# A change to a kernel

A Trainium2 kernel in raw Bass. Each change is traced through the code before it is run; then its result is given, and at the end why.

## The inputs

From the reference program:

~~~python
D_MODEL = 2048
BATCH = 1
SEQ = 256
DEPTH = 1
MIX_WIDTH = D_MODEL
ATTN_WIDTH = MIX_WIDTH // 2
LRU_WIDTH = MIX_WIDTH - ATTN_WIDTH
HEAD_DIM = 64
N_Q_HEADS = ATTN_WIDTH // HEAD_DIM
N_KV_HEADS = 4
Q_PER_KV = N_Q_HEADS // N_KV_HEADS
WINDOW = 128
BLOCK = 128
ROPE_THETA = 10000.0
LRU_BLOCK = 64
N_LRU_BLOCKS = LRU_WIDTH // LRU_BLOCK
CONV_WIDTH = 4
CONV_PAD_LEFT = 2
CONV_PAD_RIGHT = CONV_WIDTH - 1 - CONV_PAD_LEFT
LRU_C = 8.0
PEER_HEADS = 8
PEER_QDIM = 256
PEER_HALF = PEER_QDIM // 2
N_KEYS = 128
N_EXPERTS = N_KEYS * N_KEYS
PEER_TOPK = 16
PEER_CHUNK = 128
EPS = 1e-6
NEG = -1e30
Q_COLS = N_Q_HEADS * HEAD_DIM
KV_COLS = N_KV_HEADS * HEAD_DIM
IN_COLS = Q_COLS + 2 * KV_COLS + 2 * LRU_WIDTH
DEPTH_2 = 2
N_A_LAYERS = DEPTH_2 // 2
N_B_LAYERS = DEPTH_2 - N_A_LAYERS
SSD_EXPAND = 2
SSD_D_INNER = SSD_EXPAND * D_MODEL
SSD_HEAD_DIM = 64
SSD_N_HEADS = SSD_D_INNER // SSD_HEAD_DIM
SSD_N_GROUPS = 8
SSD_HEADS_PER_GROUP = SSD_N_HEADS // SSD_N_GROUPS
def setup_inputs(seed=0):
    out = dict(first_inputs(seed))
    for name, value in second_inputs(seed + 1).items():
        if name != "x":
            out[name + "_2"] = value
    return out
def setup_inputs(seed=0):
    import zlib
    import numpy as np
    out = dict(_drawn_inputs(seed))
    spreads = {}
    factors = {'sink': 8.0,
     'fwd_ba': 8.0,
     'fwd_bx': 8.0,
     'bwd_ba': 8.0,
     'bwd_bx': 8.0,
     'g_attn_out': 4.927,
     'g_lru_out': 5.356,
     'g_ffn': 8.0,
     'ada_b_2': 6.647,
     'ln_g_2': 3.938,
     'ln_b_2': 4.016,
     'a_conv_b_2': 8.0,
     'a_D_2': 8.0,
     'a_norm_g_2': 8.0}
    for name, (base, spread) in spreads.items():
        noise = np.random.default_rng([zlib.crc32(name.encode()), seed]).standard_normal(out[name].shape)
        drawn = base * np.exp(spread * noise) if base else spread * noise
        out[name] = __import__('jax').numpy.asarray(drawn.astype(out[name].dtype))
    for name, factor in factors.items():
        out[name] = (out[name] * factor).astype(out[name].dtype)
    return out
~~~

## The kernel

This version passes the check below. Parts that the changes do not touch are left out, as marked.

~~~python
from contextlib import ExitStack
import numpy as np
import concourse.bass as bass
from concourse import mybir
ALU = mybir.AluOpType
ACT = mybir.ActivationFunctionType
AX = mybir.AxisListType
F32 = mybir.dt.float32
F32R = mybir.dt.float32r
BF16 = mybir.dt.bfloat16
U32 = mybir.dt.uint32
ds = bass.ds
P = 128
S = 256
TT = S // P
D = 2048
KC = D // P
TILE = 1024
# ... lines 19 to 30 left out
EB = NK // QUARTERS
ADA = 512
# ... lines 33 to 70 left out
FIRST_BODY = {}
BODIES = 0
for _name, _n in STREAM:
    FIRST_BODY[_name] = BODIES
# ... lines 75 to 90 left out
        self.eng, self.sem, self.n = eng, sem, 0
# ... lines 92 to 111 left out
def build(nc, a, out):
    ctx = ExitStack()
    with ctx:
# ... lines 115 to 119 left out
        def sem(name):
            if name not in names:
                names[name] = ctx.enter_context(nc.semaphore(name))
            return names[name]
        PS = psum("PS", [P, 8, 512])
        X = sb("X", [P, TT, D])
# ... lines 126 to 151 left out
        stat = sb("stat", [P, 16])
# ... lines 153 to 234 left out
        xbc = sb("xbc", [P, BC, S], F32, ssd)
# ... lines 236 to 278 left out
        ada_k = sb("ada_k", [P, 3, ADA], F32, segments)
        ada_acc_k = sb("ada_acc_k", [P, 3, ADA], F32, segments)
# ... lines 281 to 295 left out
        hi_done, lo_done, tile_used = sem("hi_done"), sem("lo_done"), sem("tile_used")
# ... lines 297 to 301 left out
        ACT_BLOCKS = {"gate": 0, "w_pq": 8, "up0": 24, "up1": 56, "up2": 88, "up3": 120, "z": 152, "k2": 184, "q2": 208}
# ... lines 303 to 342 left out
        def tile_source(name, j, u, half=0):
# ... lines 344 to 349 left out
        def _(sp):
            sp.dma_start(X[:, 0, :], a["x"][:, 0, :]).then_inc(x_loaded[0], 16)
            sp.dma_start(pc[:, :], a["pc"]).then_inc(params_loaded, 16)
            sp.dma_start(X[:, 1, :], a["x"][:, 1, :]).then_inc(x_loaded[1], 16)
# ... lines 354 to 384 left out
            for n, (tt, columns) in enumerate(((0, slice(0, TILE)), (0, slice(TILE, D)), (1, slice(0, TILE)),
                                               (1, slice(TILE, TILE + 512)), (1, slice(TILE + 512, D)))):
                sp.wait_ge(sem("out_ready"), n + 1)
                sp.dma_start(out[:, tt, columns], X[:, tt, columns]).then_inc(sem("stored"), 16)
            sp.wait_ge(sem("stored"), 80)
        @block.gpsimd
        def _(pool):
# ... lines 392 to 400 left out
            def low(body, u):
                pool.wait_ge(hi_done, 4 * body + u + 1)
                pool.tensor_tensor(w_lo[:, u, :], raw[:, u, :], w_hi[:, u, :].bitcast(F32), ALU.subtract)\
                    .then_inc(lo_done, 1)
# ... lines 405 to 418 left out
            def ada_tile(stage, segment, k, q, slot, buffer):
                pool.wait_ge(sem(f"ada_used{slot}"), k + (ADA_LOADS[stage, slot] + 1))
                pool.dma_start(buffer[:, slot, :], a["ada_w"][3 * k + (48 * segment + q)])\
                    .then_inc(sem(f"ada_loaded{slot}"), 16)
# ... lines 423 to 425 left out
            for quarter in range(1, QUARTERS):
# ... lines 427 to 429 left out
                down = f"down{quarter - 1 if quarter < 3 else 3}"
# ... lines 431 to 433 left out
            pool.dma_start(row[:, :], a["rows"][0].partition_broadcast(P)).then_inc(sem("rows_loaded"), 16)
# ... lines 435 to 461 left out
            for r in range(2):
                pool.dma_start(a_rows[:, r, :], a["rows"][1 + r].partition_broadcast(P)).then_inc(sem("rows_loaded"), 16)
            pool.dma_start(cd[:, :], a["cd"]).then_inc(sem("distances_loaded"), 16)
            with pool.Fori(0, 16) as k:
                ada_tiles("kv2", k, ada_k)
# ... lines 467 to 473 left out
        def _(pe):
# ... lines 475 to 507 left out
            def channel_blocks(name, free, before):
                with pe.Fori(0, NB[name]) as j:
                    for b in range(2):
                        pe.wait_ge(free, 2 * j + before + b + 1)
# ... lines 512 to 528 left out
            def turned_pair(name, rows):
                n = TURNS[name]
                def turn_chunk(c):
                    if c % 4 == 0:
                        pe.wait_ge(sem("rows_scaled"), 4 * n + c // 4 - 3)
                        pe.wait_ge(sem("rows_scaled_too"), 4 * n + c // 4 - 3)
                    if c >= 6:
                        pe.wait_ge(xt_lo_done, KC * n + c - 5)
                    for tt in range(TT):
                        last = pe.transpose(turned_at(name, c)[:, tt * P:tt * P + P], rows[:, tt, c * P:c * P + P], ident)
                    last.then_inc(xt_turned, 1)
                def chunk_products(c):
# ... lines 541 to 545 left out
                    for b in range(2):
                        u = 2 * b + h
                        last = wide_pair(PAIR_BANKS[name][b], w_hi[:, u, w], w_lo[:, u, w], c)
                        if b == 0 and c % 8 == 7:
# ... lines 550 to 561 stand in the diff
                start = 2
                for end, work in between:
                    if end > start:
                        with pe.Fori(start, end) as j:
                            for b in range(2):
                                pe.wait_ge(free, 2 * j + before + b + 1)
# ... lines 568 to 570 left out
                with pe.Fori(start, NB[name]) as j:
                    for b in range(2):
                        pe.wait_ge(free, 2 * j + before + b + 1)
# ... lines 574 to 599 left out
            def first_turn():
                for c in range(KC):
                    if c >= 8:
                        pe.wait_ge(xt_lo_done, c - 7)
                    for tt in range(TT):
                        last = pe.matmul(PS[:, c % 8, tt * P:tt * P + P], X[:, tt, c * P:c * P + P], diag[:, tt, :],
# ... lines 606 to 706 left out
            def recurrent_sum():
                pe.wait_ge(sem("y_low"), LC)
                pe.wait_ge(sem("lru_squared"), 1)
# ... lines 710 to 722 stand in the diff
                                  skip_group_check=True)
                        pe.matmul(o, y_lo[:, m, t_], w_hi[:, t % 4, c], start=False, stop=False,
                                  skip_group_check=True)
                        last = pe.matmul(o, y_hi[:, m, t_], w_lo[:, t % 4, c], start=False, stop=m == 15,
                                         skip_group_check=True)
                return last
# ... lines 729 to 738 left out
            for t in range(30):
                if t == 16:
                    pe.wait_ge(sem("lru_root"), 1)
                out_tile(t).then_inc(tile_used, 1)
                if t == 4:
# ... lines 744 to 751 stand in the diff
            turned_pair("w_pq", x_rows)
            pe.wait_ge(act_free, 2 + ACT_BLOCKS["w_pq"])
# ... lines 754 to 801 left out
            def up_stage(quarter, n_before):
# ... lines 803 to 813 left out
                if quarter > 1:
                    pe.wait_ge(sem("peer_added"), 2 * quarter - 2)
# ... lines 816 to 828 stand in the diff
                                  skip_group_check=True)
                        pe.matmul(o, st(st_lo, st2_lo, u)[:, t], w_hi[:, u, c], start=False, stop=False,
                                  skip_group_check=True)
                        last = pe.matmul(o, st(st_hi, st2_hi, u)[:, t], w_lo[:, u, c], start=False, stop=stop,
                                         skip_group_check=True)
                return last
            def down_stage(quarter, n_before, spreading, sums):
                down = f"down{quarter}"
# ... lines 837 to 839 left out
                def body(j, half, **at_end):
                    for u in range(4):
# ... lines 842 to 844 left out
                        down_tile(down, j, u, half).then_inc(tile_used, 1)
                def first_body(half):
                    for u in range(4):
                        last_block = None
                        if half == 0 and u == 0 and quarter < 3:
                            last_block = 2 + ACT_BLOCKS[f"up{quarter + 1}"] + EB
                        down_tile(down, 8 * half, u, half, start=u == 0, last_block=last_block).then_inc(tile_used, 1)
# ... lines 852 to 862 left out
                for u in range(4):
                    if spreading and u < 2:
                        spread_parts(14 + u, n_before, u, 4 + 2 * u)
                    down_tile(down, 7, u, 0, stop=u == 3).then_inc(tile_used, 1)
# ... lines 867 to 875 left out
                for u in range(4 if quarter < 3 else 2):
                    if spreading and u % 2 == 0:
                        spread_parts(30 + u // 2, n_before, u // 2, u)
                    down_tile(down, 15, u, 1, stop=u == 3).then_inc(tile_used, 1)
# ... lines 880 to 887 stand in the diff
            down_stage(1, 0, False, 2)
# ... lines 889 to 895 stand in the diff
                step_product()
# ... lines 897 to 934 left out
            def y_pair(b):
# ... lines 936 to 942 left out
                for rows, k, m in heads:
                    pe.matmul(PS[rows, 5 + b % 2, 0:S], xd[:, g % 2, 0, k:k + 64], ex[:, m, 0:S], start=True, stop=False,
                              skip_group_check=True)
                for rows, k, m in heads:
                    pe.matmul(PS[rows, 5 + b % 2, P:S], xd[:, g % 2, 1, k:k + 64], ex[:, m, S:S + P],
# ... lines 948 to 1015 left out
            norm_tile(63, (0,)).then_inc(sem("first_rows"), 1)
# ... lines 1017 to 1020 left out
            wide_blocks("k2", sem("halves_added"), WIDE["k2"])
            ada_sum("a_out", 3, ada_acc_a)
            pe.wait_ge(sem("halves_added"), 2 + WIDE["k2"] + 24)
# ... lines 1024 to 1047 left out
            def head_scores(h, groups):
# ... lines 1049 to 1054 left out
                pe.wait_ge(act_free, 2 + ACT_BLOCKS["q2"] + 3 * h + groups[-1] + 1)
# ... lines 1056 to 1101 left out
            def out_tile(i, rows=range(TT)):
                part, pair = OUT_TILES[i]
                pe.wait_ge(lo_done, 4 * FIRST_BODY["b_out"] + i + 1)
                pe.wait_ge(sem("o_low"), 2 * pair + 2)
                for k in range(2):
                    chunk = 2 * pair + k
                    for tt in rows:
                        o, t, c = PS[:, 2 * part + tt, :], slice(tt * P, tt * P + P), slice(k * 512, k * 512 + 512)
                        pe.matmul(o, o_hi[:, chunk, t], w_hi[:, i % 4, c], start=chunk == 0, stop=False,
                                  skip_group_check=True)
                        pe.matmul(o, o_lo[:, chunk, t], w_hi[:, i % 4, c], start=False, stop=False,
                                  skip_group_check=True)
                        last = pe.matmul(o, o_hi[:, chunk, t], w_lo[:, i % 4, c], start=False, stop=chunk == DH - 1,
                                         skip_group_check=True)
                return last
            pe.wait_ge(act_free, 2 + ACT_BLOCKS["q2"] + 24)
            for i in range(14):
                if i == 3:
                    pe.wait_ge(sem("dist_added"), DH)
                out_tile(i).then_inc(tile_used, 1)
# ... lines 1122 to 1127 left out
            out_tile(14, (0,))
            out_tile(15, (0,)).then_inc(sem("first_rows"), 1)
            out_tile(14, (1,)).then_inc(tile_used, 1)
            out_tile(15, (1,)).then_inc(tile_used, 1)
        @block.scalar
        def _(act):
            def high(body, u, first=False):
                act.wait_ge(raw_loaded[u], 16 * (body + 1))
                if not first:
                    act.wait_ge(tile_used, 4 * body + u - 3)
                act.activation(w_hi[:, u, :], raw[:, u, :], ACT.Copy).then_inc(hi_done, 1)
            def half_out(name, i, b, bank=None):
                act.wait_ge(sem("halves_added"), i + (WIDE[name] + 1))
# ... lines 1141 to 1150 stand in the diff
                        if u % 2 == 1:
                            act.wait_ge(tile_used, 4 * (j + FIRST_BODY[name]) + u + 1)
                            half_out(name, 2 * j + u // 2, u // 2).then_inc(sem("half_out"), 1)
                            act.sem_inc(act_free, 1)
                        high(j + FIRST_BODY[name] + 1, u)
            def bodies(name, evac=None, start=0, n=None, last=False):
                n = NB[name] if n is None else n
                with act.Fori(start, start + n) as j:
                    for u in range(4):
                        if not last:
                            high(j + FIRST_BODY[name] + 1, u)
# ... lines 1162 to 1164 left out
            def first_turned(ahead):
                for c in range(KC):
                    ahead(c)
# ... lines 1168 to 1170 left out
            def scaled_rows(name, rows, c):
                for piece in ROWS_AT.get(c, ()):
                    columns = slice(piece * 512, piece * 512 + 512)
                    act.activation(rows[:, 0, columns], X[:, 0, columns], ACT.Copy, scale=stat[:, 12:13])\
                        .then_inc(sem("rows_scaled"), 1)
            def high_ahead(name, c):
                if c == 14:
                    high(FIRST_BODY[name] + 1, 0)
            def balanced(name, scale, bias, ahead):
                n = TURNS[name]
                for c in range(KC):
                    ahead(c)
# ... lines 1183 to 1192 left out
            def first_root():
                act.activation(stat[:, 10:11], stat[:, 11:12], ACT.Sqrt)
# ... lines 1195 to 1197 left out
            for tt in range(TT):
                act.wait_ge(x_loaded[tt], 16)
                act.activation(PS[:, 0:4, :].rearrange("p b n -> p (b n)"), X[:, tt, :], ACT.Square,
                               accum_out=stat[:, tt:tt + 1]).then_inc(sem("x_squared"), 1)
                act.wait_ge(sem("x_squared"), tt + 1)
            act.wait_ge(params_loaded, 16)
            root(stat[:, 2:4], stat[:, 0:2], 1.0 / D, "eps").then_inc(sem("rms_root"), 1)
            def first_high(c):
                if c % 4 == 2:
                    high(0, c // 4, first=True)
# ... lines 1208 to 1269 left out
            def probs(n):
# ... lines 1271 to 1274 left out
                for i in range(4):
                    last = act.activation(pr[:, i, :], sc[:, i, :], ACT.Exp, bias=sm[:, n, 0, i:i + 1],
                                          accum_out=sm[:, n, 2, i:i + 1])
# ... lines 1278 to 1284 left out
            def row_squares(tt):
                act.wait_ge(sem("attn_out"), 4 * tt + 4)
                act.activation(y_scrap, yn[:, tt, :], ACT.Square, accum_out=stat[:, tt:tt + 1])\
# ... lines 1288 to 1311 left out
            root(stat[:, 2:4], stat[:, 0:2], 1.0 / QC, "eps").then_inc(sem("rms_root"), 1)
# ... lines 1313 to 1323 left out
            def half_squares(tt, half, before=0):
                act.wait_ge(sem("x_half"), before + 2 * half + tt + 1)
# ... lines 1326 to 1331 stand in the diff
                    act.wait_ge(sem("y_mixed"), 1)
                    act.activation(rr[:, 1, :, :], convT[:, :, :], ACT.Square).then_inc(sem("lru_squared"), 1)
# ... lines 1334 to 1338 left out
                if t in (20, 21):
# ... lines 1340 to 1352 stand in the diff
                               scale=pc[:, PC["g_ffn"] + c:PC["g_ffn"] + c + 1]).then_inc(xt_hi_done, 1)
# ... lines 1354 to 1357 left out
            for tt in range(TT):
                for u in (2 * tt, 2 * tt + 1):
                    high(FIRST_BODY["up0"] + 1, u)
# ... lines 1361 to 1379 left out
            def up_stage(quarter):
# ... lines 1381 to 1384 left out
                if quarter > 1:
                    act.wait_ge(stage_lo_done, CHUNKS[f"down{quarter - 2}"] + 2 * EB)
                with act.Fori(0, 15) as j:
                    for u in range(4):
                        high(j + (f + 1), u)
                        if u % 2 == 1:
                            gelu(2 * j + u // 2, u // 2, j + f)
                high(f + 16, 0)
                high(f + 16, 1)
# ... lines 1394 to 1397 left out
                high(f + 16, 2)
                high(f + 16, 3)
                gelu(31, 1, f + 15)
            def down_stage(quarter, more=False):
                f = FIRST_BODY[f"down{quarter}"]
                def body(j, first_chunk):
                    for u in range(4):
                        high(j + (f + 1), u)
# ... lines 1406 to 1408 left out
                body(7, 0)
# ... lines 1410 to 1416 stand in the diff
                for u in range(4 if quarter < 3 else 2):
                    high(f + 16, u)
# ... lines 1419 to 1425 left out
            down_stage(1)
# ... lines 1427 to 1443 stand in the diff
            def silu(i, b):
# ... lines 1445 to 1447 left out
            def convolved_body(j, ahead=None, banks=(0, 1)):
                for u in range(4):
                    if u % 2 == 1:
                        act.wait_ge(tile_used, 4 * j + (4 * FIRST_BODY["xbc"] + u + 1))
                        half_out("xbc", 2 * j + u // 2, u // 2, banks[u // 2]).then_inc(sem("half_out"), 1)
                    if banks == (0, 1) or u:
                        high(j + (FIRST_BODY["xbc"] + 1), u)
                    if ahead and u == 3:
                        ahead()
# ... lines 1457 to 1475 left out
            act.activation(stat[0:SHEADS, 12:13], pc[0:SHEADS, PC["a_log"]:PC["a_log"] + 1], ACT.Exp)\
# ... lines 1477 to 1495 left out
            def squares(g, chunks, gated):
                act.wait_ge(sem("y_gated"), gated)
                return act.activation(sq[:, chunks, :], xbc[:, 4 * g + chunks.start:4 * g + chunks.stop, :], ACT.Square)
# ... lines 1499 to 1542 left out
            root(stat[:, 6:8], a_moments[:, :, 1], 1.0, "ln_eps").then_inc(sem("ln_root"), 1)
# ... lines 1544 to 1583 left out
            def head_exp(h):
                act.wait_ge(sem("head_max"), h + 1)
                act.activation(sc2[:, 0:384], sc2[:, 0:384], ACT.Exp, bias=sm2[:, h % 2, 2:3],
                               accum_out=sm2[:, h % 2, 4:5])
                act.activation(sc2[:, 384:1152], sc2[:, 384:1152], ACT.Exp, bias=sm2[:, h % 2, 3:4],
                               accum_out=sm2[:, h % 2, 5:6]).then_inc(sem("head_exp"), 1)
# ... lines 1590 to 1621 left out
            root(stat[:, 6:8], moments[:, :, 1], 1.0, "ln_eps").then_inc(sem("ln_root"), 1)
        @block.vector
        def _(dve):
            link = Chain(dve, dve_link)
            def low(body, u):
                dve.wait_ge(hi_done, 4 * body + u + 1)
                dve.tensor_tensor(w_lo[:, u, :], raw[:, u, :], w_hi[:, u, :].bitcast(F32), ALU.subtract)\
                    .then_inc(lo_done, 1)
# ... lines 1630 to 1680 left out
            def row_scales(n):
                dve.wait_ge(sem("rms_root"), n + 2)
                dve.reciprocal(stat[:, 12:14], stat[:, 2:4]).then_inc(sem("rstd_done"), 1)
# ... lines 1684 to 1717 left out
            dve.memset(stat[:, 11:12], 1.0).then_inc(sem("root_operand"), 1)
# ... lines 1719 to 1791 left out
            def maxima(n):
# ... lines 1793 to 1803 left out
                link(dve.tensor_reduce(sm[:, n, 0, :], sc[:, :, :], AX.X, ALU.max))
# ... lines 1805 to 1842 left out
                dve.tensor_tensor(y_lo[:, LC + c, :], convT[:, c, :], y_hi[:, LC + c, :].bitcast(F32), ALU.subtract)\
                    .then_inc(sem("y_low"), 1)
# ... lines 1845 to 1850 stand in the diff
                low(f + t // 4, t % 4)
                if t == 4:
# ... lines 1853 to 1859 left out
                if t in (17, 18):
                    if t == 17:
                        dve.wait_ge(tile_used, 4 * FIRST_BODY["w_out"] + 16)
# ... lines 1863 to 1888 stand in the diff
            bodies("w_pq", queries, 1, NB["w_pq"] - 1)
# ... lines 1890 to 1935 left out
            for h in range(2):
# ... lines 1937 to 1939 left out
                link(dve.tensor_reduce(slots[:, h, :, :], match, AX.X, ALU.add))
            dve.wait_ge(sem("pick_exp"), 1)
            link(dve.tensor_reduce(rsum[:, :], pick[:, :, :], AX.X, ALU.add))
# ... lines 1943 to 1953 left out
            for slot in range(3):
                dve.sem_inc(sem(f"ada_used{slot}"), 1)
# ... lines 1956 to 1973 left out
            def apply_parts(n, n_before, quarter, b, bank):
# ... lines 1975 to 1978 left out
                dve.tensor_reduce(gate_sum[:, b, :, :], parts, AX.X, ALU.add).then_inc(sem("gates_summed"), 1)
                dve.wait_ge(sem("gates_summed"), n + (n_before + 1))
                dve.tensor_tensor(x, x, gate_sum[:, b, :, :], ALU.mult).then_inc(sem("gates_applied"), 1)
            def ada_product(stage, k, slot, buffer, acc):
                n = ADA_LOADS[stage, slot]
                dve.wait_ge(sem(f"ada_loaded{slot}"), 16 * k + 16 * (n + 1))
                dve.wait_ge(sem(f"ada_used{slot}"), k + (n + 1))
                dve.scalar_tensor_tensor(acc[:, slot, :], buffer[:, slot, :], silu_c[:, ds(k, 1)], acc[:, slot, :],
                                         ALU.mult, ALU.add).then_inc(sem(f"ada_used{slot}"), 1)
# ... lines 1988 to 1991 left out
            def up_stage(quarter, n_before, next_spread=None):
                f = FIRST_BODY[f"up{quarter}"]
                down = f"down{quarter - 1}"
                link(dve.memset(acc_up[:, :, :], 0.0))
                def body(j):
                    for u in range(4):
                        low(j + (f + 1), u)
# ... lines 1999 to 2001 left out
                        else:
                            ada_product(f"up{quarter}", j, u // 2, ada, acc_up)
# ... lines 2004 to 2010 left out
                low(f + 16, 0)
                for b in range(2):
                    apply_parts(30 + b, n_before, quarter - 1, b, 2 + 2 * b)
                low(f + 16, 1)
# ... lines 2015 to 2017 left out
                for slot in range(2):
                    ada_product(f"up{quarter}", 15, slot, ada, acc_up)
# ... lines 2020 to 2022 left out
                low(f + 16, 2)
                low(f + 16, 3)
            def stage_hid(quarter, chunk, seq, u):
                dve.wait_ge(stage_hi_done, seq + (CHUNKS[f"down{quarter}"] + 1))
                dve.tensor_tensor(st(st_lo, st2_lo, u), one(hid[quarter % 2], chunk), st(st_hi, st2_hi, u).bitcast(F32),
                                  ALU.subtract).then_inc(stage_lo_done, 1)
            def add_half(quarter, half):
                dve.wait_ge(tile_used, 4 * (FIRST_BODY[f"down{quarter}"] + 8 * half + 8))
                if quarter:
                    dve.wait_ge(sem("peer_added"), 2 * quarter - 1 + half)
# ... lines 2033 to 2039 stand in the diff
                    x = X[:, tt, half * TILE:half * TILE + TILE]
                    last = dve.tensor_tensor(x, x, banks(4 * half + 2 * tt, 2), ALU.add)
                last.then_inc(sem("peer_added"), 1)
            def down_stage(quarter, n_before=0, spreading=False, sums=None, products=True, next_spread=None, more=False):
                f = FIRST_BODY[f"down{quarter}"]
                if products:
                    link(dve.memset(acc_down[:, :, :], 0.0))
                def body(j, first_chunk, half, last_spread=False):
                    for u in range(4):
                        low(j + (f + 1), u)
# ... lines 2050 to 2057 left out
                        if products and u:
                            ada_product(f"down{quarter}", j, u - 1, ada, acc_down)
# ... lines 2060 to 2074 left out
                if spreading:
                    low(f + 16, 0)
# ... lines 2077 to 2079 left out
                for u in range(4 if quarter < 3 else 2):
                    if not (spreading and u == 0):
                        low(f + 16, u)
                    if more:
                        stage_hid(quarter + 1, u, u, u)
                    if products and u:
                        ada_product(f"down{quarter}", 15, u - 1, ada, acc_down)
                    if next_spread and u in (1, 2):
                        key_rows(u - 1, *next_spread, u - 1)
# ... lines 2089 to 2101 stand in the diff
            dve.wait_ge(lo_done, 4 * (FIRST_BODY["up0"] + POOL_BODIES + 1))
            with dve.Fori(POOL_BODIES, NB["up0"]) as j:
                for u in range(4):
                    low(j + (FIRST_BODY["up0"] + 1), u)
# ... lines 2106 to 2109 left out
            down_stage(1, sums=2, next_spread=(2 * EB, 2 * EB))
            up_stage(3, 2 * EB, next_spread=(3 * EB, 3 * EB))
# ... lines 2112 to 2119 stand in the diff
            row_scales(2)
            dve.wait_ge(sem("gain_done"), 1)
            def last_down_work(c):
                scaled_rows("xbc", X, c)
                if c == 5:
                    low(FIRST_BODY["xbc"], 3)
                if c in (10, 12):
                    ada_product("down3", 15, c // 2 - 4, ada, acc_down)
# ... lines 2128 to 2136 left out
                    dve.wait_ge(tile_used, 4 * j + (4 * FIRST_BODY["xbc"] + 2 * b + 2))
# ... lines 2138 to 2142 left out
            def rows_scaled(tt):
# ... lines 2144 to 2147 left out
                dve.tensor_tensor(X[:, tt, :], X[:, tt, :], row[:, :], ALU.mult).then_inc(sem("x3_done"), 1)
# ... lines 2149 to 2161 left out
            link(dve.tensor_scalar(stat[hp, 13:14], stat[hp, 12:13], -1.0, None, ALU.mult))
            convolved_body(3)
            link(dve.tensor_scalar(dtp[:, 0, :], dts[:, 0, :], stat[hp, 13:14], None, ALU.mult))
# ... lines 2165 to 2247 left out
            for n in range(SHEADS):
# ... lines 2249 to 2260 left out
                low(FIRST_BODY["z"] + n // 4 + 1, n % 4)
                if n % 4 and n < 62:
                    ada_product("z", n // 4, n % 4 - 1, ada_z, ada_acc_z)
# ... lines 2264 to 2280 left out
            ada_product("z", 15, 1, ada_z, ada_acc_z)
            ada_product("z", 15, 2, ada_z, ada_acc_z)
# ... lines 2283 to 2288 left out
            A_PARTS = ((0, 1024, 0, 2), (1024, 512, 4, 1), (1536, 512, 6, 1))
            def part_product(part, tt):
# ... lines 2291 to 2297 stand in the diff
            def part_added(part, tt):
                first, n, bank, step = A_PARTS[part]
                x = X[:, tt, first:first + n]
                link(dve.scalar_tensor_tensor(x, x, ALPHA, a_product[:, tt, 0:n], ALU.mult, ALU.add))
            def part_moments(part, tt):
                first, n, bank, step = A_PARTS[part]
                for c in range(first // 512, (first + n) // 512):
                    link.post(dve.bn_stats(a_bn[:, tt, c, :], X[:, tt, c * 512:c * 512 + 512]))
# ... lines 2306 to 2312 left out
            for i in range(4 * NB["a_out"]):
# ... lines 2314 to 2317 left out
                if i < 62:
                    low(f + 1 + i // 4, i % 4)
# ... lines 2320 to 2327 left out
                for _ in range(products_at[i]):
                    ada_product("a_out", products // 3, products % 3, ada_a, ada_acc_a)
# ... lines 2330 to 2341 left out
            link(dve.reciprocal(stat[:, 8:10], stat[:, 6:8]))
            dve.scalar_tensor_tensor(stat[:, 2:4], a_moments[:, :, 0], -1.0, stat[:, 8:10], ALU.mult, ALU.mult)\
                .then_inc(sem("ln_scale"), 1)
            def normed_rows(c):
                for piece in ROWS_AT.get(c, ()):
                    columns = slice(piece * 512, piece * 512 + 512)
                    dve.tensor_scalar(X[:, 1, columns], X[:, 1, columns], stat[:, 9:10], stat[:, 3:4], ALU.mult, ALU.add)\
# ... lines 2349 to 2358 stand in the diff
                dve.wait_ge(sem("rows_scaled"), 12)
                dve.wait_ge(sem("rows_scaled_too"), 12)
                link(dve.tensor_tensor(X[:, tt, :], X[:, tt, :], a_rows[:, 0, :], ALU.mult))
                last = dve.tensor_tensor(X[:, tt, :], X[:, tt, :], a_rows[:, 1, :], ALU.add)
# ... lines 2363 to 2366 left out
            def product_bodies(name, start, end, first_k):
                with dve.Fori(start, end) as j:
                    if name in WIDE:
                        link.loop_from(j, start, 2)
                    for u in range(4):
                        low(j + FIRST_BODY[name] + 1, u)
                        if u % 2 == 1 and name in WIDE:
                            halves_added(name, one(k2T, 2 * j + u // 2), 2 * j + u // 2, u // 2)
                        if u:
                            ada_product("kv2", j + first_k, u - 1, ada_k, ada_acc_k)
# ... lines 2377 to 2384 stand in the diff
            product_bodies("k2", 1, 3, 0)
            rows_applied(0)
            product_bodies("k2", 3, 6, 0)
            rows_applied(1)
            product_bodies("k2", 6, 12, 0)
# ... lines 2390 to 2403 left out
            for t in range(16, 48):
                low(f + t // 4, t % 4)
# ... lines 2406 to 2417 left out
            def head_maxima(h):
# ... lines 2419 to 2437 left out
                link.post(dve.tensor_reduce(sm2[:, r, 0:1], sc2[:, 0:384], AX.X, ALU.max))
                link(dve.tensor_reduce(sm2[:, r, 1:2], sc2[:, 384:1152], AX.X, ALU.max))
# ... lines 2440 to 2457 left out
            for i in range(24):
# ... lines 2459 to 2465 left out
                low(f + i // 2, 2 * (i % 2))
                low(f + i // 2, 2 * (i % 2) + 1)
            f = FIRST_BODY["b_out"]
            def part_products(part, rows=range(TT)):
                c = slice(part * 512, part * 512 + 512)
                if part == 0:
# ... lines 2472 to 2478 stand in the diff
            def part_sums(part, rows=range(TT)):
                c = slice(part * 512, part * 512 + 512)
                link.wait()
                for tt in rows:
                    link.post(dve.scalar_tensor_tensor(X[:, tt, c], X[:, tt, c], ALPHA, last_product[:, tt, :],
                                                       ALU.mult, ALU.add))
            def part_stats(part, rows=range(TT)):
                c = slice(part * 512, part * 512 + 512)
                link.wait()
                for tt in rows:
                    link.post(dve.bn_stats(bn[:, tt, part, :], X[:, tt, c]))
# ... lines 2490 to 2492 left out
            for i in range(12):
                low(f + 1 + i // 4, i % 4)
# ... lines 2495 to 2515 left out
            link(dve.tensor_scalar(stat[:, 2:4], moments[:, :, 0], -1.0, None, ALU.mult))
            dve.wait_ge(sem("rows_loaded"), 80)
            def centred(tt, half):
                c = slice(half * TILE, half * TILE + TILE)
                link.post(dve.scalar_tensor_tensor(X[:, tt, c], X[:, tt, c], stat[:, 2 + tt:3 + tt], last_rows[:, 0, c],
                                                   ALU.add, ALU.mult))
            def finished(tt, c):
                dve.scalar_tensor_tensor(X[:, tt, c], X[:, tt, c], stat[:, 8 + tt:9 + tt], last_rows[:, 1, c],
# ... lines 2524 to 2527 left out
            link(dve.reciprocal(stat[:, 8:10], stat[:, 6:8]))
            finished(0, slice(0, TILE))
            finished(0, slice(TILE, D))
# ... lines 2531 to 2533 left out
            finished(1, slice(0, TILE))
            finished(1, slice(TILE, TILE + 512))
# ... lines 2536 to 2614 left out
    half = HD // 2
# ... lines 2616 to 2648 left out
~~~

## The check

Each version is built for the chip and then run in the instruction-level simulator with its race detector on. The run must end, and the outputs must be finite and agree with the reference within bounds. A version can fail by a data race, a semaphore race, a deadlock, NaN or inf, wrong values, a read of memory that it has not written, or a refusal by the build. The simulator fills memory that was never written with NaN and refuses most reads of bytes that still belong to an earlier tile. The race detector takes semaphore waits and drains, with what follows from them, as order. Queue order serves between TensorE's matmuls and transposes, except in the row-tile case below; on another engine it does not order a compute instruction's write after an earlier compute instruction's read, whatever the distance. It also counts as data races, when nothing orders them, two engines on one PSUM bank and 32-partition quadrant, reads included; two matmuls from different row tiles of one tiling mode into one bank and quadrant; and two Pool instructions in which different Q7 cores both read or both write the same 16 partitions, the cores being counted from each operand's start partition. A wait on an engine's compute instruction covers its earlier compute instructions. Most reads of SBUF or PSUM bytes last written under another tensor's name are refused, padding included.

## Change 1, to the kernel above

~~~diff
--- before.py
+++ after.py
@@ -550,12 +550,13 @@
                             last.then_inc(tile_used, 1)
                     if c == KC - 1:
                         last.then_inc(tile_used, 2)
-                for c in range(6):
+                for c in range(4):
                     turn_chunk(c)
                 for c in range(KC):
                     chunk_products(c)
-                    if c + 6 < KC:
-                        turn_chunk(c + 6)
+                    for ahead in ((4, 5) if c == 0 else (c + 5,)):
+                        if ahead < KC:
+                            turn_chunk(ahead)
             def wide_blocks(name, free, before, between=()):
                 for b in range(2):
                     wide_block(name, 1, b)
@@ -710,13 +711,13 @@
                 for c in range(LC):
                     last = pe.matmul(PS[:, 7, 0:S], ones, rr[:, 1, c, :], start=c == 0, stop=c == LC - 1)
                 last.then_inc(sem("lru_summed"), 1)
-            def out_tile(t, rows=range(TT)):
+            def out_tile(t, rows=range(TT), groups=range(2)):
                 half, m = t // 16, t % 16
                 pe.wait_ge(lo_done, 4 * FIRST_BODY["w_out"] + t + 1)
                 if half == 0:
                     pe.wait_ge(sem("y_low"), m + 1)
                 for tt in rows:
-                    for g in range(2):
+                    for g in groups:
                         o = PS[:, 4 * half + 2 * tt + g, :]
                         t_, c = slice(tt * P, tt * P + P), slice(g * 512, g * 512 + 512)
                         pe.matmul(o, y_hi[:, m, t_], w_hi[:, t % 4, c], start=m == 0, stop=False,
@@ -744,8 +745,10 @@
                     recurrent_sum()
             out_tile(30, (0,))
             out_tile(31, (0,)).then_inc(sem("first_rows"), 1)
-            out_tile(30, (1,)).then_inc(tile_used, 1)
-            out_tile(31, (1,)).then_inc(tile_used, 1)
+            out_tile(30, (1,), (0,))
+            out_tile(31, (1,), (0,)).then_inc(sem("first_rows"), 1)
+            out_tile(30, (1,), (1,)).then_inc(tile_used, 1)
+            out_tile(31, (1,), (1,)).then_inc(tile_used, 1)
             pe.wait_ge(sem("x_half"), 3)
             spare_products(28, 4)
             pe.wait_ge(sem("x1_done"), 1)
@@ -816,13 +819,13 @@
                     ada_sum(f"down{quarter - 2}", 3, acc_down)
                 with pe.Fori(1, 16) as j:
                     spread_body(j)
-            def down_tile(name, j, u, half, start=False, stop=False, last_block=None, rows=(1, 0)):
+            def down_tile(name, j, u, half, start=False, stop=False, last_block=None, rows=(1, 0), groups=range(2)):
                 pe.wait_ge(lo_done, 4 * (j + FIRST_BODY[name]) + u + 1)
                 pe.wait_ge(stage_lo_done, 4 * j + (CHUNKS[name] + u + 1))
                 for tt in rows:
                     if tt == 0 and last_block:
                         pe.wait_ge(act_free, last_block)
-                    for g in range(2):
+                    for g in groups:
                         o = PS[:, 4 * half + 2 * tt + g, :]
                         t, c = slice(tt * P, tt * P + P), slice(g * 512, g * 512 + 512)
                         pe.matmul(o, st(st_hi, st2_hi, u)[:, t], w_hi[:, u, c], start=start, stop=False,
@@ -880,8 +883,10 @@
                 if quarter == 3:
                     down_tile(down, 15, 2, 1, rows=(0,))
                     down_tile(down, 15, 3, 1, stop=True, rows=(0,)).then_inc(sem("first_rows"), 1)
-                    down_tile(down, 15, 2, 1, rows=(1,)).then_inc(tile_used, 1)
-                    down_tile(down, 15, 3, 1, stop=True, rows=(1,)).then_inc(tile_used, 1)
+                    down_tile(down, 15, 2, 1, rows=(1,), groups=(0,))
+                    down_tile(down, 15, 3, 1, stop=True, rows=(1,), groups=(0,)).then_inc(sem("first_rows"), 1)
+                    down_tile(down, 15, 2, 1, rows=(1,), groups=(1,)).then_inc(tile_used, 1)
+                    down_tile(down, 15, 3, 1, stop=True, rows=(1,), groups=(1,)).then_inc(tile_used, 1)
             up_stage(1, 0)
             down_stage(0, 0, False, 1)
             up_stage(2, EB)
@@ -889,7 +894,7 @@
             up_stage(3, 2 * EB)
             down_stage(2, 3 * EB, True, None)
             down_stage(3, 0, False, 3)
-            pe.wait_ge(sem("x_half"), 7)
+            pe.wait_ge(sem("x_half"), 8)
             spare_products(28, 4)
             turned_pair("xbc", X)
             def step_and_modulation():
@@ -1141,10 +1146,10 @@
                 return act.activation(second_half[:, b, :], PS[:, b if bank is None else bank, S:2 * S], ACT.Copy)
             def wide_bodies(name):
                 for b in range(2):
+                    high(FIRST_BODY[name] + 1, b + 1)
                     act.wait_ge(tile_used, 4 * FIRST_BODY[name] + 2 * b + 2)
                     half_out(name, b, b, PAIR_BANKS[name][b]).then_inc(sem("half_out"), 1)
                     act.sem_inc(act_free, 1)
-                    high(FIRST_BODY[name] + 1, b + 1)
                 high(FIRST_BODY[name] + 1, 3)
                 with act.Fori(1, NB[name]) as j:
                     for u in range(4):
@@ -1326,6 +1331,10 @@
                 act.activation(PS[:, 2 * tt:2 * tt + 2, :].rearrange("p b n -> p (b n)"),
                                X[:, tt, half * TILE:half * TILE + TILE], ACT.Square,
                                accum_out=stat[:, 14 * half + tt:14 * half + tt + 1]).then_inc(sem("x_squared"), 1)
+            def quarter_squares(g, before=0):
+                act.wait_ge(sem("x_half"), before + 4 + g)
+                act.activation(PS[:, 2 + g, :], X[:, 1, TILE + 512 * g:TILE + 512 * g + 512], ACT.Square,
+                               accum_out=stat[:, 15 - 10 * g:16 - 10 * g]).then_inc(sem("x_squared"), 1)
             for t in range(30):
                 high(f + t // 4, t % 4)
                 if t == 1:
@@ -1340,13 +1349,15 @@
                     half_squares(t - 20, 0)
             half_squares(0, 1)
             high(f + 7, 2)
-            half_squares(1, 1)
-            act.wait_ge(sem("sums_added"), 1)
+            for g in range(2):
+                quarter_squares(g)
+            act.wait_ge(sem("sums_added"), 2)
             root(stat[:, 2:4], stat[:, 0:2], 1.0 / D, "eps").then_inc(sem("rms_root"), 1)
-            high(f + 7, 3)
             act.wait_ge(sem("rstd_done"), 3)
             for c in range(KC):
                 scaled_rows("w_pq", x_rows, c)
+                if c == 1:
+                    high(f + 7, 3)
                 high_ahead("w_pq", c)
                 act.wait_ge(xt_turned, KC + c + 1)
                 act.activation(xt_hi[:, c, :], turned_at("w_pq", c), ACT.Identity,
@@ -1410,7 +1421,7 @@
                 if quarter == 3:
                     body(8, 4)
                     for tt in range(TT):
-                        half_squares(tt, 0, 4)
+                        half_squares(tt, 0, 5)
                     first_root()
                 with act.Fori(9 if quarter == 3 else 8, 15) as j:
                     body(j, 4 * j - 28)
@@ -1427,17 +1438,19 @@
             up_stage(3)
             down_stage(2, more=True)
             down_stage(3)
-            half_squares(0, 1, 4)
+            half_squares(0, 1, 5)
             high(FIRST_BODY["xbc"], 2)
-            half_squares(1, 1, 4)
-            act.wait_ge(sem("sums_added"), 2)
+            for g in range(2):
+                quarter_squares(g, 5)
+            act.wait_ge(sem("sums_added"), 4)
             root(stat[:, 2:4], stat[:, 0:2], 1.0 / D, "eps").then_inc(sem("rms_root"), 1)
-            high(FIRST_BODY["xbc"], 3)
             act.wait_ge(sem("mod_done"), 6)
             act.wait_ge(sem("gain_done"), 1)
             act.wait_ge(sem("rstd_done"), 4)
             def final_rows(c):
                 scaled_rows("xbc", X, c)
+                if c == 1:
+                    high(FIRST_BODY["xbc"], 3)
                 high_ahead("xbc", c)
             balanced("xbc", gain, mod[:, 0:KC], final_rows)
             act.sem_inc(sem("conv_read"), 2)
@@ -1845,6 +1858,15 @@
             def add_columns(tt, half):
                 x = X[:, tt, half * TILE:half * TILE + TILE]
                 dve.tensor_tensor(x, x, banks(4 * half + 2 * tt, 2), ALU.add).then_inc(sem("x_half"), 1)
+            def add_quarter(g):
+                x = X[:, 1, TILE + 512 * g:TILE + 512 * g + 512]
+                dve.tensor_tensor(x, x, PS[:, 6 + g, :], ALU.add).then_inc(sem("x_half"), 1)
+            def sums_added(n):
+                dve.wait_ge(sem("x_squared"), 6 * n + n // 2)
+                dve.tensor_tensor(stat[:, 0:2], stat[:, 0:2], stat[:, 14:16], ALU.add).then_inc(sem("sums_added"), 1)
+                dve.wait_ge(sem("sums_added"), 2 * n - 1)
+                dve.wait_ge(sem("x_squared"), 6 * n + n // 2 + 1)
+                dve.tensor_tensor(stat[:, 1:2], stat[:, 1:2], stat[:, 5:6], ALU.add).then_inc(sem("sums_added"), 1)
             f = FIRST_BODY["w_out"] + 1
             dve.wait_ge(lo_done, 4 * f)
             for t in range(30):
@@ -1863,26 +1885,26 @@
                     add_columns(t - 17, 0)
             dve.wait_ge(sem("first_rows"), 1)
             add_columns(0, 1)
+            dve.wait_ge(sem("first_rows"), 2)
+            add_quarter(0)
             dve.wait_ge(tile_used, 4 * FIRST_BODY["w_out"] + 32)
-            add_columns(1, 1)
+            add_quarter(1)
             low(f + 7, 2)
-            dve.wait_ge(sem("x_half"), 4)
+            dve.wait_ge(sem("x_half"), 5)
             dve.sem_inc(sem("x1_done"), 1)
-            dve.wait_ge(sem("x_squared"), 6)
-            dve.tensor_tensor(stat[:, 0:2], stat[:, 0:2], stat[:, 14:16], ALU.add).then_inc(sem("sums_added"), 1)
+            sums_added(1)
             row_scales(1)
             for c in range(KC):
                 scaled_rows("w_pq", x_rows, c)
                 if c == 5:
                     low(f + 7, 3)
-                if c == 15:
-                    low(f + 8, 0)
                 dve.wait_ge(xt_hi_done, KC + c + 1)
                 dve.scalar_tensor_tensor(xt_lo[:, c, :], turned_at("w_pq", c), pc[:, PC["g_ffn"] + c:PC["g_ffn"] + c + 1],
                                          xt_hi[:, c, :].bitcast(F32), ALU.mult, ALU.subtract).then_inc(xt_lo_done, 1)
+            low(f + 8, 0)
             for b in range(2):
+                low(f + 8, b + 1)
                 halves_added("w_pq", pqT[:, b, :], b, b, PAIR_BANKS["w_pq"][b])
-                low(f + 8, b + 1)
             low(f + 8, 3)
             queries = lambda i, b: halves_added("w_pq", one(pqT, i), i, b)
             queries.links = 1
@@ -2033,7 +2055,7 @@
                 if quarter == 3:
                     for tt in range(TT):
                         add_columns(tt, half)
-                    dve.wait_ge(sem("x_half"), 2 * half + 6)
+                    dve.wait_ge(sem("x_half"), 2 * half + 7)
                     dve.sem_inc(sem("peer_added"), 1)
                     return
                 for tt in (1, 0):
@@ -2089,13 +2111,15 @@
                 if quarter < 3:
                     add_half(quarter, 1)
                     return
-                dve.wait_ge(sem("first_rows"), 2)
+                dve.wait_ge(sem("first_rows"), 3)
                 dve.wait_ge(sem("peer_added"), 6)
                 add_columns(0, 1)
+                dve.wait_ge(sem("first_rows"), 4)
+                add_quarter(0)
                 dve.wait_ge(tile_used, 4 * FIRST_BODY["xbc"])
-                add_columns(1, 1)
+                add_quarter(1)
                 low(FIRST_BODY["xbc"], 2)
-                dve.wait_ge(sem("x_half"), 8)
+                dve.wait_ge(sem("x_half"), 10)
                 dve.sem_inc(sem("peer_added"), 1)
             for r in range(2):
                 key_rows(r, 0, 0, r, first=True)
@@ -2112,8 +2136,7 @@
             dve.wait_ge(act_free, 2 + ACT_BLOCKS["up3"] + EB)
             down_stage(2, 3 * EB, spreading=True, products=False, more=True)
             down_stage(3, sums=3)
-            dve.wait_ge(sem("x_squared"), 10)
-            dve.tensor_tensor(stat[:, 0:2], stat[:, 0:2], stat[:, 14:16], ALU.add).then_inc(sem("sums_added"), 1)
+            sums_added(2)
             dve.wait_ge(sem("mod_done"), 6)
             dve.tensor_tensor(gain[:, :], mod[:, 16:32], pc[:, PC["g_final"]:PC["g_final"] + KC], ALU.mult)\
                 .then_inc(sem("gain_done"), 1)
@@ -2291,7 +2314,7 @@
                 first, n, bank, step = A_PARTS[part]
                 dve.wait_ge(sem("gate_loaded"), 16)
                 if part == 2 and tt == 0:
-                    dve.wait_ge(sem("first_rows"), 3)
+                    dve.wait_ge(sem("first_rows"), 5)
                 else:
                     dve.wait_ge(tile_used, 4 * f + (32, 48, 64)[part])
                 link(dve.tensor_tensor(a_product[:, tt, 0:n], banks(bank + step * tt, step), a_gate[:, first:first + n], ALU.mult))
@@ -2349,10 +2372,9 @@
                         .then_inc(sem("rows_scaled_too"), 1)
                 if c in (0, 5):
                     low(f + 16, 3 if c else 2)
-                if c == 15:
-                    low(f + 17, 0)
             dve.wait_ge(sem("ln_scale"), 1)
             balanced("k2", pc[:, PC["ln_g"]:PC["ln_g"] + KC], pc[:, PC["ln_b"]:PC["ln_b"] + KC], normed_rows)
+            low(FIRST_BODY["k2"] + 1, 0)
             link(dve.memset(ada_acc_k[:, :, :], 0.0))
             def rows_applied(tt):
                 dve.wait_ge(sem("rows_loaded"), 48)
@@ -2377,8 +2399,8 @@
                 if name in WIDE:
                     link.end(end - start)
             for b in range(2):
+                low(FIRST_BODY["k2"] + 1, b + 1)
                 halves_added("k2", k2T[:, b, :], b, b, PAIR_BANKS["k2"][b])
-                low(FIRST_BODY["k2"] + 1, b + 1)
                 ada_product("kv2", 0, b, ada_k, ada_acc_k)
             low(FIRST_BODY["k2"] + 1, 3)
             ada_product("kv2", 0, 2, ada_k, ada_acc_k)
@@ -2472,7 +2494,7 @@
                     dve.wait_ge(sem("gate_loaded"), 32)
                 for tt in rows:
                     if part == 3 and tt == 0:
-                        dve.wait_ge(sem("first_rows"), 4)
+                        dve.wait_ge(sem("first_rows"), 6)
                     else:
                         dve.wait_ge(tile_used, 4 * f + (7, 8, 12, 16)[part])
                     link.post(dve.tensor_tensor(last_product[:, tt, :], PS[:, 2 * part + tt, :], gate_row[:, c], ALU.mult))
~~~

### Trace

1. Hunks in order.
- `turned_pair`: four turns ahead, then c=4,5 after product 0, then c+5.
- `out_tile`, `down_tile`: new `groups`, selecting 512-column banks.
- w_out tail and down3 tail: row tile 1 split per bank, with an extra `first_rows` increment each.
- PE `x_half` wait 7 becomes 8.
- Scalar `wide_bodies`: `high(.., b+1)` moves before the wait on `tile_used`.
- Scalar `quarter_squares`: PS banks 2 and 3, stat columns 15 and 5; `sums_added` waits 2 and 4; `high(f+7,3)` and `high(xbc,3)` move to c==1.
- Vector `add_quarter`, `sums_added`; `low` moves for w_pq and k2; renumbered `x_half` and `first_rows` waits.

2. Turn order. Old: turns 0..5, product c, turn c+6. New: turns 0..3, product 0, turns 4 and 5, product 1, turn 6, product c, turn c+5. Last: c=10 turns 15; c=11 would turn 16, excluded. All 16 turns occur once. The wait `xt_lo_done, KC * n + c - 5` for c>=6 asks for c-5 lows: turn 6 asks 1, and product 1 precedes it. Turn c+5 asks for c lows, that is, chunks 0..c-1, already needed by product c. The producers of those lows are vector steps, which need only turns 0..c-1. `rows_scaled` at c=4 asks 4n-2, at c=8 4n-1, at c=12 4n. Product 0 now sits before turn 4.

3. Could product 0 wait on something that needs turn 4? The products read `w_hi[:, u, w], w_lo[:, u, w]` of all u=0..3 in the body, so product 0 needs `lo_done` for the four tiles of the first body; its exact waits are in left-out lines 541 to 545. For w_pq, tile 3 is `high(f+7, 3)`, now at c==1 on the scalar engine, and tile 3's low at c==5 on the vector engine: `if c == 5: low(f + 7, 3)`. FIRST_BODY["w_out"]+8 is w_pq's body 0, and here f = w_out+1, so f+7 is that body; its u=3 low is issued in vector trip c=5.

4. Which h needs u=3? `u = 2 * b + h`, and `if b == 0 and c % 8 == 7` releases tile h at c=7 and 15: a tile has 1024 columns; w depends on c%8. So h = c // 8, and b=0 uses u=h, b=1 uses u=2+h. For c<8 tiles 0 and 2 serve; for c>=8 tiles 1 and 3. Tile 3 is thus needed at product 8 at the earliest. Semaphore `lo_done` counts in order, so product 0 needs count 3 (tiles 0,1,2) and product 8 needs 4.

5. Vector trip c=5 runs `low(f+7,3)` and waits `hi_done`; scalar issues tile 3 at c==1, after `scaled_rows`. That high waits `tile_used >= 4*body+u-3 = 4(f+7)`, that is, all 32 w_out tiles. PE increments the last two in the (1,),(1,) calls, before `turned_pair`. Met. The `xt_turned` waits for c=0 do not depend on it. Vector trip 5 needs xt_hi_done for c=5 only afterwards; PE turn 5 comes after product 0, which needs lo of chunk 0. No cycle.

6. `high_ahead`: at c==14, `high(FIRST_BODY[name] + 1, 0)` waits `tile_used >= 4*(w_pq+1)-3 = 4*w_pq+1`. Product 7 with b=0,h=0 gives +1. The scalar at c=14 first needs turns to 13 (c=13), which PE issues after product 8. Product 7 precedes, so it is met.

7. `low(f + 8, 0)`, previously at c==15, now after the loop: it writes w_lo slot 0, raw slot 0 read. It waits `hi_done >= 4*(f+8)+1`. Does writing w_lo[0] race with readers? high waited for `tile_used` after product 7 (b==0), which covers w_lo[0] reads, and hi_done carries that order. Does PE need that low before the loop ends? PE's next use is `wide_block(name,1,b)`. No.

8. Scalar `wide_bodies`, b=0: new order `high(F+1, 1)` first, which waits `tile_used >= 4(F+1)+1-3 = 4F+2`; then `tile_used >= 4F+2`, then half_out. b=1: `high(F+1, 2)` waits 4F+3, then 4F+4. Do the increments match slot freeing? Quoted lines: c=7 b=0 +1 (tile 0), and `if c == KC - 1: last.then_inc(tile_used, 2)`, with one from line 550's `last.then_inc(tile_used, 1)`. The intervening lines 545 to 550 are partly left out.

9. Count: c%8==7 and b==0 gives +1 at c=7 and +1 at c=15: totals 4F+1 and 4F+2. At KC-1, +2 gives 4F+4. So 4F+2 comes when b=0 is finished at c=15, freeing tiles 0 and 1. high slot 1 needs 4F+2: same value as the half_out wait, so no extra dependency. high slot 2 needs 4F+3, while half_out(1) needs 4F+4, given in one step. Same conditions plus `raw_loaded`.

10. Does moving the high make a cycle? raw_loaded[1] for body F+1 needs a DMA whose slot is free once the low of body F, slot 1, has read raw. That low is long done. In high-then-half_out order, vector's `halves_added` comes after `low(f+8, b+1)`. Vector: low(f+8,1) waits hi_done from the scalar high b=0, then halves_added waits half of PS and scalar's half_out. Scalar b=0: `act.wait_ge(sem("halves_added"), i + (WIDE[name] + 1))` for i=0 needs WIDE[name]+1, whose base counts earlier additions. For b=1 it needs one more.

11. Is that b=1 wait met? The threshold WIDE+1+i looks as if it requires halves_added to reach an initial offset; between names the base is given by earlier increments, and halves_added(i) waits half_out(i) in some form. `second_half[:, b]` is double buffered, so i asks for i-1 additions (with an offset of 2 or so). b=1 therefore asks nothing of addition 0 beyond base, or at most addition 0, which vector reaches after low(f+8,1). Scalar has high(1) issued before half_out(0), so low 1 cannot block. For low(f+8,2) before halves_added(1): scalar high(2) precedes half_out(1). No cycle.

12. k2's vector side: `low(k2+1, b+1)` before halves_added, matched by wide_bodies; low(k2+1,0) moved after `balanced`. The scalar's k2 high_ahead at c=14 is unaffected. xbc: `convolved_body` keeps its order, `if banks == (0, 1) or u`, left alone.

13. w_out tail. Row tile 0 tiles 30,31 give first_rows 1. Then group 0 of row 1 in bank 4+2+0=6, first_rows 2. Then group 1 in bank 7, tile_used 31 and 32. The matmul flags are per m, with stop at m==15; each bank still gets m=14,15. w_out tile 30 in slot 2 remains until its last use, where tile_used is raised. `add_quarter(0)` reads PS[:,6] after first_rows>=2, when PE goes on to bank 7. `add_quarter(1)` reads bank 7 after tile_used 4*w_out+32. Bank 7 was earlier `recurrent_sum`'s, at t==4-ish or later; half 1 matmul start at t=16 follows `lru_root`. Fine.

14. x_half counts: add_columns t=17,18 → 1,2; (0,1) → 3; quarters → 4,5. Scalar: half_squares(0,1) waits 0+2+0+1=3; quarter_squares(g) waits 4+g: 4,5. PE waits x_half 3 before `spare_products(28, 4)`. What banks does this write? It waited 3 before, when (1,1) at 4 read banks 6 and 7; now 3 has the same meaning. Scalar writes quarters to banks 2 and 3, previously half_squares(1,..) to PS[:,2:4]: same banks. x1_done waits 5.

15. PE's banks after `x1_done`: turned_pair w_pq turns into banks that could include 2 and 3 while squares write there. Old: x1_done was raised after x_half 4, and turn 0 waits rows_scaled_too 4n-3, raised by the vector after row_scales, hence after the root and all squares. Still so: row_scales(1) follows sums_added(1), which waits x_squared 7.

16. x_squared: first 2 from startup; w_out: 2+2+... half 0: two → 4; half_squares(0,1) → 5; quarters → 6,7. sums_added(1): wait 6*1+0=6, add stat 14:16 into 0:2 where columns are 14 (tt 0, half 1) and 15 (g=0: 15:16). Quarter 1: column 15-10=5 (5:6). wait 7, adds 5. Second round n=2: waits 13 and 14. Actual: 7+2=9, +1=10, quarters 11, 12. Are there others in between? Attention `row_squares` increments a semaphore hidden in line 1288. Old: sums_added(1) waited 6, second waited 10 with four from the round, so old total 6 at round 1 and 10 at round 2, giving no hidden increments in between.

17. New total: 6 is old end of round 1, new 7. Round 2: 7+2=9 (half 0), 10 (half_squares(0,1)), 11 (g=0), 12 (g=1). sums_added(2) asks 6*2+2//2=13 first. n//2 for n=2 is 1, so 12+1=13, then 14.

18. That disagrees, so the base must be checked. Startup gives 2, waited `tt + 1`. Round 1 old: half 0 two → 4, half 1 two → 6. Matches with 6. Round 2 old: 6+4=10, matches with 10. New, round 1: 2+2+1+2=7, and waits 6 and 7 match the formula 6n+n//2 = 6, 7. Round 2: 7+2+1+2=12; the correct waits would be 11 and 12.

19. Could later x_squared increments reach 13? Scalar after `quarter_squares(g, 5)` blocks on `act.wait_ge(sem("sums_added"), 4)`. That needs vector's second addition of sums_added(2), which is behind x_squared 13. Only hidden lines could add: half_squares calls seen are t in (20,21) via `half_squares(t - 20, 0)`, the pair at 1413, and the tails. An unseen increment between the rounds would have broken the old constant 10: with one extra, old count 11 would have let the wait pass early, and the stat columns 14:16 be read unordered, a race the passing version cannot have.

20. The vector's wait on 13 with at most 12 increments never ends; the scalar waits on sums_added 4, with the count at 2. PE then stops in turned_pair xbc on rows_scaled.

21. Remaining places. x_half round 2: add_half(3,0) → 6,7, waited 2*0+7=7; scalar 5+0+tt+1=6,7. (0,1) → 8, scalar 5+2+1=8, PE 8; quarters 9,10, scalar 5+4+g=9,10; final wait 10. Consistent. first_rows: 2 from w_out, down3 3 and 4, a_out 5, b_out 6: matches the waits.

22. Stat column 5 in 5:6 is written by accum_out. Operands are fp32 SBUF and one PSUM input, legal.

23. Weighing: the added semaphore arithmetic in `sums_added(2)` is certain on every schedule, as 13 exceeds the reachable 12. Nothing earlier in time showed a race. The forecast is a hang at the final norm's row statistics, after down3.

Verdict before the run: it deadlocks (chance of passing: 4 in 100).

### Result

The version deadlocked.

~~~text
DeadlockException: Deadlock detected!
simulate(): machine quiescent with 7 timeline(s) still parked — deadlock:
  The program has branches, so an instruction said to be still to come may never run.
  Core 0: DVE is stuck at I-21051 (TensorTensor, kernel.py:1866): x_squared (Sem211) is 12 and must be >= 13. Everything found on this core that adds to it has run; ACT I-15548 (Activation, kernel.py:1336) is the last in program order.
  Core 0: SP is stuck at I-23991 (FusedRegOps, just before kernel.py:359): lo_done (Sem105) is 635 and must be >= 636. PL I-1693 (TensorTensor, kernel.py:403) would add 1, but comes 3 instructions after I-1682, where PL is stuck; 252 more instructions would add to it.
  Core 0: PL is stuck at I-1682 (RegisterMove, just before kernel.py:403): lo_done (Sem105) is 635 and must be >= 636. DVE I-21085 (TensorTensor, kernel.py:1641) would add 1, but comes 21 instructions after I-21051, where DVE is stuck; 252 more instructions would add to it.
  Core 0: ACT is stuck at I-15550 (Activation, kernel.py:1197): sums_added (Sem229) is 2 and must be >= 4. DVE I-21051 (TensorTensor, kernel.py:1866) would add 1, but DVE is stuck at it; 1 more instruction would add to it.
  Core 0: PE is stuck at I-7299 (EventSemaphore, just before kernel.py:538): rows_scaled (Sem171) is 4 and must be >= 5. ACT I-15554 (Activation, kernel.py:1179) would add 1, but comes 2 instructions after I-15550, where ACT is stuck; 7 more instructions would add to it.
~~~

## Trying a fix

Steps 16 to 20 found this fault. DVE I-21051 is the first addition of `sums_added(2)`: `6 * n + n // 2` asks `x_squared` for 13, while all increments give 12. ACT's `sums_added` wait for 4, at 2, follows. The waits must ask 6 and 7, then 11 and 12: `5 * n + 1` and `5 * n + 2`.

~~~diff
--- before.py
+++ after.py
@@ -1863,8 +1863,8 @@
                 dve.tensor_tensor(x, x, PS[:, 6 + g, :], ALU.add).then_inc(sem("x_half"), 1)
             def sums_added(n):
-                dve.wait_ge(sem("x_squared"), 6 * n + n // 2)
+                dve.wait_ge(sem("x_squared"), 5 * n + 1)
                 dve.tensor_tensor(stat[:, 0:2], stat[:, 0:2], stat[:, 14:16], ALU.add).then_inc(sem("sums_added"), 1)
                 dve.wait_ge(sem("sums_added"), 2 * n - 1)
-                dve.wait_ge(sem("x_squared"), 6 * n + n // 2 + 1)
+                dve.wait_ge(sem("x_squared"), 5 * n + 2)
                 dve.tensor_tensor(stat[:, 1:2], stat[:, 1:2], stat[:, 5:6], ALU.add).then_inc(sem("sums_added"), 1)
             f = FIRST_BODY["w_out"] + 1
~~~

Each round adds five squares to the two from startup, so 5 * n + 1 covers columns 14 and 15 and 5 * n + 2 covers column 5. Round 1 keeps its thresholds, which the run has already passed. The remaining risk lies behind the second round: the xbc and k2 turns with the shorter lead, the reordered k2 lows, and the waits on renumbered semaphores. Their printed counts agree, so a pass is likely. Chance of passing: 87 in 100.

The patched version passed the check.

The run confirms both new waits in both rounds, and shows that the parts behind the second round neither deadlock nor race in the simulator; the patched version was not run on a chip. The patch cures the fault: each addition still waits for the squares it reads, with no order beyond that, and nothing of the change is given up. No run tested any other hunk alone. The printed code shows no other place to mend.

## Why change 1 failed

The rule comes from the code and the messages: a wait above every increment that can come before it never ends. Before the change, two separate constants, 6 and 10, protected these lines, each equal to the cumulative count at the end of its round. The change put one formula in their place, which was right for the first round alone. A chip would hang too; the Trainium skill's page on debugging hangs names unsatisfiable semaphore waits as a cause.

The trace in hindsight. The forecast of the trace was right, by the right cause; steps 17 and 18 decided it. Step 3 is false where it says that product 0 needs all four tiles of the first body: by `u = 2 * b + h` a product reads two of them, as step 4 then works out. Had product 0 needed the fourth, PE would have stopped in w_pq, because that tile's low stands in vector trip 5, behind turn 4, which now follows product 0.

Steps 4 to 11 rested partly on left-out lines (the setting of `h` in the products, the base of `halves_added`; the `tile_used` releases are printed), and step 11 settled for "an offset of 2 or so", a guess. Step 19 inferred that no hidden increment lies between the rounds; the count in the message settles this. Step 20 foretold PE's stop, and the message shows it.

The failing run already went through the w_out round and down3 with the new `x_half` waits. The later `first_rows` values 5 and 6, and the reordered k2 lows of step 12, were first reached by the patched version, which passed.

To carry over. When a change alters how many increments a round posts on a cumulative semaphore, work out for every round the cumulative count that each wait must cover, and compare it with the wait formula at each n, because a formula that is right for the first round may overshoot or fall short in a later one.
